# A change to a kernel

A Trainium2 kernel in raw Bass. Each change is traced through the code before it is run; then its result is given, and at the end why.

## The inputs

From the reference program:

~~~python
D_MODEL = 1024
BATCH = 1
SEQ = 2048
DEPTH = 1
DEC_BATCH = 1
DEC_SEQ = 32
PAST_LEN = 4096
CHUNK = 64
HEAD_DIM = 64
N_HEADS = 8
N_KV_HEADS = 2
GROUP = N_HEADS // N_KV_HEADS
ATTN_WIDTH = N_HEADS * HEAD_DIM
KV_WIDTH = N_KV_HEADS * HEAD_DIM
CONV_WIDTH = D_MODEL // 2
MIX_WIDTH = ATTN_WIDTH + CONV_WIDTH
IN_COLS = ATTN_WIDTH + 2 * KV_WIDTH + 2 * CONV_WIDTH
WINDOW = 128
WINDOW_CHUNKS = WINDOW // CHUNK
ROT_DIM = HEAD_DIM // 4
ROPE_THETA = 500000.0
ATTN_SCALE = HEAD_DIM ** -0.5
CONV_K = 31
FFN_CONV_K = 3
D_FF = 2816
PLE_DIM = 256
LN_EPS = 1e-5
DEEPNORM_ALPHA = (2.0 * DEPTH) ** 0.25
DEEPNORM_BETA = (8.0 * DEPTH) ** -0.25
kernel_name = 'hybrid_streaming_conformer_swa_step'
_drawn_inputs = setup_inputs
def setup_inputs(seed: int = 0) -> dict:
    key = jax.random.key(seed)
    ks = jax.random.split(key, 26)
    def nrm(k, shape, scale):
        return jax.random.normal(k, shape, jnp.float32) * scale
    return {
        'x_prompt': nrm(ks[0], (BATCH, SEQ, D_MODEL), 1.0),
        'x_sample': nrm(ks[1], (DEC_BATCH, DEC_SEQ, D_MODEL), 1.0),
        'p_prompt': nrm(ks[2], (DEPTH, BATCH, SEQ, PLE_DIM), 1.0),
        'p_sample': nrm(ks[3], (DEPTH, DEC_BATCH, DEC_SEQ, PLE_DIM), 1.0),
        'cache_attn_k': nrm(ks[4], (DEPTH, DEC_BATCH, WINDOW, N_KV_HEADS, HEAD_DIM), 1.0),
        'cache_attn_v': nrm(ks[5], (DEPTH, DEC_BATCH, WINDOW, N_KV_HEADS, HEAD_DIM), 1.0),
        'state_conv': nrm(ks[6], (DEPTH, DEC_BATCH, CONV_K - 1, CONV_WIDTH), 0.5),
        'state_ffn_conv': nrm(ks[7], (DEPTH, DEC_BATCH, FFN_CONV_K - 1, 2 * D_FF), 1.0),
        'w_in': nrm(ks[8], (DEPTH, D_MODEL, IN_COLS), D_MODEL ** -0.5),
        'attn_sinks': nrm(ks[9], (DEPTH, N_HEADS), 0.5),
        'conv_dw_w': nrm(ks[10], (DEPTH, CONV_K, CONV_WIDTH), CONV_K ** -0.5),
        'conv_dw_b': nrm(ks[11], (DEPTH, CONV_WIDTH), 0.02),
        'conv_ln_g': 1.0 + nrm(ks[12], (DEPTH, CONV_WIDTH), 0.02),
        'conv_ln_b': nrm(ks[13], (DEPTH, CONV_WIDTH), 0.02),
        'w_out': nrm(ks[14], (DEPTH, MIX_WIDTH, D_MODEL), MIX_WIDTH ** -0.5 * DEEPNORM_BETA),
        'ln1_g': 1.0 + nrm(ks[15], (DEPTH, D_MODEL), 0.02),
        'ln1_b': nrm(ks[16], (DEPTH, D_MODEL), 0.02),
        'w_up': nrm(ks[17], (DEPTH, D_MODEL, 2 * D_FF), D_MODEL ** -0.5),
        'ffn_dw_w': nrm(ks[18], (DEPTH, FFN_CONV_K, 2 * D_FF), FFN_CONV_K ** -0.5),
        'ffn_dw_b': nrm(ks[19], (DEPTH, 2 * D_FF), 0.02),
        'w_down': nrm(ks[20], (DEPTH, D_FF, D_MODEL), D_FF ** -0.5 * DEEPNORM_BETA),
        'ln2_g': 1.0 + nrm(ks[21], (DEPTH, D_MODEL), 0.02),
        'ln2_b': nrm(ks[22], (DEPTH, D_MODEL), 0.02),
        'w_pe': nrm(ks[23], (DEPTH, PLE_DIM, D_MODEL), PLE_DIM ** -0.5 * DEEPNORM_BETA),
        'w_pg': nrm(ks[24], (DEPTH, D_MODEL, D_MODEL), D_MODEL ** -0.5),
        'b_pg': nrm(ks[25], (DEPTH, D_MODEL), 0.02),
    }
def setup_inputs(seed=0):
    import zlib
    import numpy as np
    out = dict(_drawn_inputs(seed))
    spreads = {}
    factors = {'attn_sinks': 32.859,
     'conv_dw_b': 6.604,
     'conv_ln_g': 21.598,
     'conv_ln_b': 21.584,
     'ln1_g': 2.805,
     'ln1_b': 2.827,
     'ffn_dw_b': 7.32,
     'ln2_g': 7.561,
     'ln2_b': 7.76,
     'b_pg': 64.0}
    for name, (base, spread) in spreads.items():
        noise = np.random.default_rng([zlib.crc32(name.encode()), seed]).standard_normal(out[name].shape)
        drawn = base * np.exp(spread * noise) if base else spread * noise
        out[name] = jnp.asarray(drawn.astype(out[name].dtype))
    for name, factor in factors.items():
        out[name] = (out[name] * factor).astype(out[name].dtype)
    return out
~~~

## The kernel

This version passes the check below. Parts that the changes do not touch are left out, as marked.

~~~python
import numpy as np
import concourse.bass as bass
from concourse import mybir
F32 = mybir.dt.float32
F32R = mybir.dt.float32r
ALU = mybir.AluOpType
ACT = mybir.ActivationFunctionType
AX = mybir.AxisListType
P = 128
D_MODEL, SEQ, DEC, PAST = 1024, 2048, 32, 4096
CHUNK, HD, N_HEADS, N_KV, WINDOW = 64, 64, 8, 2, 128
ROT, THETA = HD // 4, 500000.0
ATTN_W, KV_W, CONV_W = N_HEADS * HD, N_KV * HD, D_MODEL // 2
CONV_K, FFN_K, D_FF, PLE = 31, 3, 2816, 256
EPS, ALPHA, SCALE = 1e-5, 2.0 ** 0.25, HD ** -0.5
TOKENS = SEQ + DEC
KB = D_MODEL // P
HB = ATTN_W // P
FB = D_FF // P
# ... lines 20 to 26 stand in the diff
GAP = LENS[LAST]
SMP = GAP + FHALO
WIDTH = LENS[:LAST] + [SMP + DEC]
WM = max(WIDTH)
# ... lines 31 to 42 stand in the diff
    PARAMS[_n] = _at
    _at += _w
PARAM_COLS = _at
GLU = list(range(2 * HB))
KVQ = list(range(2 * HB, 2 * HB + 2 + HB))
IN_K, IN_V, IN_Q = 2 * HB, 2 * HB + 1, 2 * HB + 2
LATE = [IN_K] + list(range(IN_Q, IN_Q + HB))
N_IN = IN_Q + HB
PARTS = [list(range(0, 8)), list(range(8, 16)), list(range(16, FB))]
PANEL = {"in": 0, "out": N_IN, "pg": N_IN + KB, "u": N_IN + 2 * KB, "d": N_IN + 2 * KB + 2 * FB,
# ... lines 53 to 59 stand in the diff
def plan():
    out = []
    def stage(*what):
        out.append(what)
    def mix_at(t, k):
        if k == 0:
            stage("vt", t)
        for u in range(UNITS[t]):
            for n, name in enumerate(("scores", "divide", "turn", "mixed")):
                if k == 1 + 4 * u + n:
                    stage(name, t, u)
        if k == 5 + 4 * (UNITS[t] - 1) + 1:
# ... lines 72 to 78 left out
            stage("taps", t, *taps[k])
        if k in (7, 12, 20):
            stage("conv_in", t, {7: 1, 12: 2, 20: 3}[k])
        for name, n in (("tree", 25), ("mean", 26), ("centre", 26), ("square", 27), ("sqtree", 28), ("var", 29),
# ... lines 83 to 89 stand in the diff
            c, k = left[0]
            if k == 31:
                stage("conv_in", 0, c)
            m = min(n, k)
            stage("taps", 0, c, m)
            left[0][1] -= m
# ... lines 96 to 119 stand in the diff
    stage("conv_add", 0, 3)
    stage("tree", "cln", 0)
    stage("out_half", 0)
    stage("first_mean", HB - 1, HB)
    stage("out_half", 1)
    stage("out_half", 2)
    stage("first_norm")
    stage("out_half", 3)
    stage("out_half", 4)
    stage("lo", "cln", 0)
    for i in range(NT):
        for m in range(KB):
            stage("out", i, m)
            if ("ln1", i) in RUNNING and m:
                stage("run", i, m)
        stage("tree", "ln1", i)
        fill = [("d", i - 1, 2, m) for m in range(KB)] if i else [("in", 1, g) for g in LATE]
        if 1 <= i < LAST:
            stage("x_load", i + 1)
            fill += [("in", i + 1, g) for g in GLU + KVQ]
        if 1 <= i < LAST:
# ... lines 141 to 144 left out
            if i == LAST - 1:
# ... lines 146 to 179 left out
        for k, two_groups in enumerate(slots):
# ... lines 181 to 198 left out
            if i < LAST:
                mix_at(i + 1, k)
            else:
                for name, *some in late.get(k, ()):
                    stage(name, "ln2", i - 1, *some)
    for m in range(KB):
        stage("d", LAST, 2, m)
# ... lines 206 to 208 left out
    stage("tree", "ln2", LAST)
    stage("last_norm")
    return out
PLAN = plan()
ORDER = [e for e in PLAN if e[0] in MAIN]
NUM = {e: n for n, e in enumerate(ORDER)}
DIRECT = (("ln1", 0),)
PIECED = (("cln", 0), ("ln2", LAST))
HALVES = 5
LN_NO = {e[1:]: n for n, e in enumerate([e for e in PLAN if e[0] == "tree"])}
LAST_NO = LN_NO["ln2", LAST]
LAST_ACT = 5
PIECES = [slice(k, k + 2) for k in range(0, KB, 2)]
# ... lines 222 to 228 stand in the diff
    return sum(HB if e == ("cln", 0) else len(pieces(*e)) for e in list(LN_NO)[:n])
def ready_before(t):
    return sum(len(pieces("ln1", i)) for i in range(t))
def pieces(name, t):
    return PIECES if (name, t) in RUNNING + SPREAD else [slice(0, HB if name == "cln" else KB)]
# ... lines 234 to 238 left out
def f_slot(t, j):
    return (t * (FB + PB) + j) % FS
def unit_no(t, u):
    return sum(UNITS[:t]) + u
class Chain:
    def __init__(self, eng, sem):
        self.eng, self.sem, self.n = eng, sem, 0
    def step(self, ins):
        ins.then_inc(self.sem, 1)
        self.n += 1
    def wait(self):
        self.eng.wait_ge(self.sem, self.n)
def build(nc, I, O):
    sem = nc.alloc_semaphore
    at = [-(-nc.sbuf_base // 32) * 32]
    def place(name, cols, dt=F32, offset=None):
        size = int(np.prod(cols)) * 4
        if offset is None:
            offset = at[0]
            at[0] += -(-size // 32) * 32
        return nc.alloc_sbuf_tensor_at(name, [P, *cols], dt, offset=offset)
    HW = FHALO + WM
# ... lines 261 to 263 left out
    h_raw = place("h_raw", [KB, HW], F32, offset=h_base)
    a_hi = place("a_hi", [KB, WM], F32R)
    a_lo, a_raw = [], []
    for half in range(2):
        a_base = at[0]
        a_lo.append(place(f"a_lo{half}", [HB, WM], F32R))
        a_raw.append(place(f"a_raw{half}", [HB, WM], F32, offset=a_base))
    res = place("res", [KB, WM])
# ... lines 272 to 278 stand in the diff
    f_base = at[0]
    f_lo = place("f_lo", [FS, WM], F32R)
    x1_raw = place("x1_raw", [KB, WM], F32, offset=f_base)
    g_in = place("g_in", [HB, G_COLS])
    gate = place("gate", [2, WM])
    acc = place("acc", [2, WM])
    u_base = at[0]
# ... lines 286 to 299 stand in the diff
    ident = place("ident", [P])
    mean8 = place("mean8", [P])
    mean4 = place("mean4", [P])
    h_keep = place("h_keep", [KB, FHALO])
    zero = place("zero", [HB, FHALO])
    eps = place("eps", [1])
    spare = place("spare", [1])
    smx = place("smx", [N_HEADS])
    smax = place("smax", [N_HEADS])
    snm = place("snm", [N_HEADS])
    ssk = place("ssk", [N_HEADS])
    ssum = place("ssum", [N_HEADS])
    sesk = place("sesk", [N_HEADS])
    sden = place("sden", [N_HEADS])
    sinv = place("sinv", [N_HEADS])
    assert at[0] <= nc.sbuf_usable_end, (at[0], nc.sbuf_usable_end)
    ps = nc.alloc_psum_tensor("ps", [P, 8, 512], F32)
    def prm(name, k=0):
        return par[:, PARAMS[name] + k:PARAMS[name] + k + 1]
    pe_main = sem("pe_main")
    raw_in = [sem(f"raw_in{k}") for k in range(RS)]
    w_hi_done, w_lo_done = sem("w_hi_done"), sem("w_lo_done")
    first_hi, first_lo = sem("first_hi"), sem("first_lo")
    const_in, const_set, zero_set, state_in, cache_in = (
# ... lines 324 to 330 stand in the diff
    conv_in, conv_read, conv_done, halo_done = sem("conv_in"), sem("conv_read"), sem("conv_done"), sem("halo_done")
    z_done, down_done, sig_done, ple_done, ple_added = (
        sem(n) for n in ("z_done", "down_done", "sig_done", "ple_done", "ple_added"))
    tap0_done, taps_done, silu_done, prod_done, f_hi_done, f_lo_done, kept_done = (
        sem(n) for n in ("tap0_done", "taps_done", "silu_done", "prod_done", "f_hi_done", "f_lo_done", "kept_done"))
    sum_done, mean_done, centred, sq_done, sqsum_done, var_done, std_done, scaled, affine_done = (
        sem(n) for n in ("sum_done", "mean_done", "centred", "sq_done", "sqsum_done", "var_done", "std_done", "scaled",
                         "affine_done"))
    hi_done, h_halo, h_ready, mix_lo, att_hi, att_lo = (
        sem(n) for n in ("hi_done", "h_halo", "h_ready", "mix_lo", "att_hi", "att_lo"))
    vt_done, vtok_done, mask_set, s_done, neg_max, exp_done, prob_done, turn_done, probt_done, o_done, att_done = (
        sem(n) for n in ("vt_done", "vtok_done", "mask_set", "s_done", "neg_max", "exp_done", "prob_done", "turn_done",
                         "probt_done", "o_done", "att_done"))
    end_act, end_dve = sem("end_act"), sem("end_dve")
    dve_step, act_step = sem("dve_step"), sem("act_step")
    y_out, rows_out, cache_out = sem("y_out"), sem("rows_out"), sem("cache_out")
# ... lines 347 to 353 left out
    def taken(eng, e):
# ... lines 355 to 359 left out
        elif kind == "in":
            eng.wait_ge(qk_done, t * (1 + HB) + (k - IN_V if k >= IN_Q else 0) + 1)
# ... lines 362 to 373 left out
            eng.wait_ge(ple_added, t * KB + k + 1)
    def prompt_and_sample(t, prompt_at, sample_at):
        return [(0, prompt_at, LENS[t])] + ([(SMP, sample_at, DEC)] if t == LAST else [])
    def windows(t):
# ... lines 378 to 384 stand in the diff
            return a_raw[1][:, :, 0:w], a_hi[:, HB:KB, 0:w], a_lo[1][:, :, 0:w], HB, w
        if name == "ln1":
            c = slice(FHALO, FHALO + w)
            return h_raw[:, :, c], h_hi[:, :, c], h_lo[:, :, c], KB, w
        return res[:, :, 0:w], None, None, KB, w
    with nc.Block() as block:
        @block.sync
        def _(sp):
            def load_behind(n):
# ... lines 394 to 404 stand in the diff
                        sp.dma_start(x1_raw[:, b, 0:WIDTH[1]],
                                     I["xT"].rearrange("(b p) t -> p b t", p=P)[:, b, STARTS[1]:STARTS[1] + WIDTH[1]]
                                     ).then_inc(x1_in, 16)
                if n == N_IN:
                    for m in range(XS):
                        sp.dma_start(xres[:, m, 0:WIDTH[0]], I["xT"][m * P:m * P + P, 0:WIDTH[0]]).then_inc(xres_in[m], 16)
                if n == 2 * N_IN:
                    sp.dma_start(O["ks"][:, 0:WINDOW - DEC], I["kc"][:, DEC:]).then_inc(cache_out, 16)
                    sp.dma_start(O["vs"][:, 0:WINDOW - DEC], I["vc"][:, DEC:]).then_inc(cache_out, 16)
            for n, e in enumerate(ORDER):
                if n >= RS:
                    sp.wait_ge(w_lo_done, n - RS + 1)
                if n == 1:
                    sp.wait_ge(x_in[0], 16)
                w = blocks_in(e) * P
                sp.dma_start(w_raw[:, n % RS, 0:w], I["panels"][panel_of(e), :, 0:w]).then_inc(raw_in[n % RS], 16)
                load_behind(n)
            last = LAST % 2
            sp.wait_ge(qk_done, NT * (1 + HB))
            sp.wait_ge(v_done, NT)
            sp.dma_start(O["kp"], k_ext[:, last, K_CACHE - WINDOW:K_CACHE]).then_inc(rows_out, 16)
            sp.dma_start(O["vp"], v_ext[:, last, K_CACHE - WINDOW:K_CACHE]).then_inc(rows_out, 16)
            sp.dma_start(O["ks"][:, WINDOW - DEC:], k_ext[:, last, K_SMP:K_SMP + DEC]).then_inc(rows_out, 16)
            sp.dma_start(O["vs"][:, WINDOW - DEC:], v_ext[:, last, K_SMP:K_SMP + DEC]).then_inc(rows_out, 16)
            sp.wait_ge(glu_done, NT * HB)
            sp.wait_ge(state_in, 16)
            sp.dma_start(O["glast"][:, 0], g_in[:, :, G_STATE - HALO:G_STATE]).then_inc(rows_out, 16)
            sp.dma_start(O["glast"][:, 1], g_in[:, :, G_END - HALO:G_END]).then_inc(rows_out, 16)
            sp.wait_ge(kept_done, 2 * FB)
            sp.dma_start(O["ulast"], u_last[:]).then_inc(rows_out, 16)
            y = O["yT"].rearrange("(b p) t -> p b t", p=P)
            for half in range(2):
                b = slice(HB * half, HB * half + HB)
                sp.wait_ge(end_act, LAST_ACT if half else HB)
                if half:
                    sp.wait_ge(end_dve, KB - LAST_ACT)
                for tok, c, cnt in prompt_and_sample(LAST, STARTS[LAST], SEQ):
                    sp.dma_start(y[:, b, c:c + cnt], res[:, b, tok:tok + cnt]).then_inc(y_out, 16)
            sp.wait_ge(rows_out, 7 * 16)
            sp.wait_ge(cache_out, 2 * 16)
            sp.wait_ge(y_out, 16 * (NT + 3))
        @block.gpsimd
        def _(pool):
# ... lines 448 to 455 left out
            for n, e in enumerate(ORDER):
                w = blocks_in(e) * P
                pool.wait_ge(w_hi_done if n else first_hi, n + 1)
                for half, c in enumerate((slice(0, w // 2), slice(w // 2, w))):
                    if n == 0 and half:
                        pool.wait_ge(w_hi_done, 1)
                    ins = pool.tensor_tensor(w_lo[:, n % WS, c], w_raw[:, n % RS, c], w_hi[:, n % WS, c].bitcast(F32),
# ... lines 463 to 467 left out
        def _(pe):
# ... lines 469 to 494 left out
            def out_half(m):
# ... lines 496 to 509 left out
            def group(e):
# ... lines 511 to 518 left out
                for k in range(done, len(xs)):
# ... lines 520 to 526 left out
                    mm = multiply(n, k, xs[k], out, k == 0, k == len(xs) - 1)
                mm.then_inc(pe_main, 1)
            def values_by_token(t):
# ... lines 530 to 538 left out
                for n, (c, keys) in enumerate(windows(t)):
                    mm = pe.transpose(ps[0:keys, AUX + n // 4, n % 4 * P:n % 4 * P + P], v_ext[:, t % 2, c:c + keys], ident[:])
                mm.then_inc(vt_done, 1)
            def scores(t, u):
                rows, keys, smp = unit(t, u)
                first = t == 0 and u == 0
                if u == 0:
                    pe.wait_ge(qk_done, (t + 1) * (1 + HB))
                    pe.wait_ge(vtok_done, t + 1)
                    if first:
                        pe.wait_ge(mask_set, 1)
                else:
                    pe.wait_ge(att_done, unit_no(t, u))
                for h in range(HB):
# ... lines 553 to 566 stand in the diff
                rows, keys, smp = unit(t, u)
                pe.wait_ge(prob_done, unit_no(t, u) + 1)
                for h in range(N_HEADS):
                    mm = pe.transpose(ps[0:keys, AUX + h // HB, h % HB * P:h % HB * P + rows], prob[0:rows, h, 0:keys],
                                      ident[0:rows, 0:rows])
# ... lines 572 to 583 stand in the diff
            def mean(name, t, done, arrived, b):
                ones = mean4 if name == "cln" else mean8
                if (name, t) in DIRECT:
                    sum_of_blocks(name, t, done, b, ones)
# ... lines 588 to 590 left out
            def sum_of_blocks(name, t, done, b, ones):
# ... lines 592 to 600 left out
                for k in range(nb):
                    if k == nb - 1 and name == "ln1" and done is mean_done:
                        pe.wait_ge(z_done, (t + 1) * KB)
                    mm = pe.matmul(ps[:, b, 0:w], ones[:], z[:, k, :], start=k == 0, stop=k == nb - 1)
                mm.then_inc(done, 1)
            def first_mean(lo, hi):
                w = WIDTH[0]
                if lo == 0:
                    pe.wait_ge(att_done, unit_no(0, UNITS[0]))
                pe.wait_ge(conv_done, hi)
                for c in range(lo, hi):
                    mm = pe.matmul(ps[:, AUX, 0:w], mean4[:], a_raw[1][:, c, 0:w], start=c == 0, stop=c == HB - 1)
                if hi == HB:
                    mm.then_inc(mean_done, 1)
            def first_variance():
                w = WIDTH[0]
                for c in range(HB):
                    pe.wait_ge(sq_done, c + 1)
                    mm = pe.matmul(ps[:, AUX + 1, 0:w], mean4[:], sq[:, c, 0:w], start=c == 0, stop=c == HB - 1)
                mm.then_inc(var_done, 1)
            def last_mean(m):
# ... lines 622 to 624 left out
                pe.wait_ge(down_done, (LAST * 3 + 2) * KB + m + 1)
                mm = pe.matmul(ps[:, AUX, 0:w], mean8[:], res[:, m, 0:w], start=m == 0, stop=m == KB - 1)
                if m == KB - 1:
                    mm.then_inc(mean_done, 1)
            def last_variance():
                w = WIDTH[LAST]
                for k in range(KB):
                    if k % 2 == 0:
                        pe.wait_ge(sq_done, END + k // 2 + 1)
                    mm = pe.matmul(ps[:, AUX + 1, 0:w], mean8[:], sq[:, k, 0:w], start=k == 0, stop=k == KB - 1)
# ... lines 635 to 661 left out
        def _(act):
            steps = Chain(act, act_step)
            def cast(n):
                w = blocks_in(ORDER[n]) * P
                act.wait_ge(raw_in[n % RS], 16 * (n // RS + 1))
                if n >= WS:
                    act.wait_ge(pe_main, n - WS + 1)
                act.copy(w_hi[:, n % WS, 0:w], w_raw[:, n % RS, 0:w]).then_inc(w_hi_done, 1)
            def load_x(t):
                src = I["xT"].rearrange("(b p) t -> p b t", p=P)[:, :, STARTS[t]:STARTS[t] + WIDTH[t]]
                if t:
                    computed(act, ("out", t - 1, KB - 1))
                for k in range(2):
                    act.dma_start(a_raw[k][:, :, 0:WIDTH[t]], src[:, HB * k:HB * k + HB]).then_inc(x_in[k], 16)
                if t == LAST:
                    act.wait_ge(halo_done, LAST * HB)
                    act.dma_start(g_in[:, :, G_STATE:G_SMP], I["g_state"]).then_inc(state_in, 16)
                    act.wait_ge(att_done, unit_no(LAST - 1, 0))
                    act.dma_start(k_ext[:, t % 2, K_CACHE:K_SMP], I["kc"][:, WINDOW - CHUNK:]).then_inc(cache_in, 16)
                    act.dma_start(v_ext[:, t % 2, K_CACHE:K_SMP], I["vc"][:, WINDOW - CHUNK:]).then_inc(cache_in, 16)
            def split_x(t, *halves):
# ... lines 683 to 698 stand in the diff
                    act.wait_ge(z_done, n - XS + 1)
                if m == 0 and t:
                    act.wait_ge(p_lo, t)
                act.dma_start(xres[:, n % XS, 0:WIDTH[t]], I["xT"][m * P:m * P + P, STARTS[t]:STARTS[t] + WIDTH[t]]
                              ).then_inc(xres_in[n % XS], 16)
            def take_in(e):
# ... lines 705 to 712 left out
                elif k == IN_V:
                    if t:
                        before = LENS[t - 1]
                        act.wait_ge(qk_done, (t - 1) * (1 + HB) + 1)
# ... lines 717 to 723 left out
            def conv_input(t, c):
# ... lines 725 to 733 left out
                act.copy(ps[:, CONV_BANK, 0:cols], g_in[:, c, 0:cols]).then_inc(conv_in, 1)
                if t < LAST:
                    act.wait_ge(conv_in, n + 1)
                    act.copy(g_in[:, c, 0:HALO], g_in[:, c, LENS[t]:LENS[t] + HALO]).then_inc(halo_done, 1)
            def first_tap(e):
# ... lines 739 to 742 left out
                src, n = ps[:, bank(e), :], t * FB + j
# ... lines 744 to 751 left out
                elif t == 0:
                    act.wait_ge(qk_done, 2 * (1 + HB))
                if j == 0 and 0 < t < LAST:
                    act.wait_ge(qk_done, (t + 2) * (1 + HB))
# ... lines 756 to 762 left out
            def f_high(t, j):
# ... lines 764 to 766 left out
                act.copy(f_hi[:, f_slot(t, j), 0:WIDTH[t]], ps[:, bank(("u", t, 2 * j + 1)), 0:WIDTH[t]]).then_inc(f_hi_done, 1)
# ... lines 768 to 775 left out
            def load_p(t):
                for k in range(PB):
                    act.wait_ge(z_done, (t + 1) * KB)
                    act.dma_start(xres[:, k, 0:WIDTH[t]],
                                  I["pT"][k * P:k * P + P, STARTS[t]:STARTS[t] + WIDTH[t]]).then_inc(p_in, 16)
            def split_p(t):
                act.wait_ge(p_in, 16 * PB * (t + 1))
                for k in range(PB):
                    slot_read(t * (FB + PB) + FB + k - FS)
                    ins = act.copy(f_hi[:, f_slot(t, FB + k), 0:WIDTH[t]], xres[:, k, 0:WIDTH[t]])
                ins.then_inc(p_hi, 1)
            def ple_gate(e):
                _, t, m = e
                n = t * KB + m
                computed(act, e)
                if n >= 2:
                    act.wait_ge(ple_done, n - 1)
                act.activation(gate[:, n % 2, 0:WIDTH[t]], ps[:, bank(e), 0:WIDTH[t]], ACT.Sigmoid, bias=prm("b_pg", m)
# ... lines 794 to 804 stand in the diff
                act.wait_ge(neg_max, unit_no(t, u) + 1)
                act.activation(sesk[0:rows], ssk[0:rows], ACT.Exp)
                for h in range(N_HEADS):
                    ins = act.activation(prob[0:rows, h, 0:keys], ps[0:rows, AUX + h // HB, h % HB * P:h % HB * P + keys],
                                         ACT.Exp, bias=snm[0:rows, h:h + 1], scale=SCALE, accum_out=ssum[0:rows, h:h + 1])
                ins.then_inc(exp_done, 1)
            def take_turned(t, u):
                rows, keys, smp = unit(t, u)
                act.wait_ge(turn_done, unit_no(t, u) + 1)
                for b in range(2):
                    ins = act.copy(prob_t[0:keys, HB * b:HB * b + HB, 0:rows],
                                   ps[0:keys, AUX + b, :].rearrange("p (h q) -> p h q", h=HB)[:, :, 0:rows])
                ins.then_inc(probt_done, 1)
            def take_mixed(t, u):
                rows, keys, smp = unit(t, u)
                act.wait_ge(o_done, unit_no(t, u) + 1)
                if u == 0:
                    computed(act, ("in", t, N_IN - 1))
                    if t == LAST:
                        act.copy(a_raw[0][:, :, GAP:SMP], zero[:])
                if smp:
# ... lines 826 to 833 stand in the diff
                act.copy(a_hi[:, 0:HB, 0:WIDTH[t]], a_raw[0][:, :, 0:WIDTH[t]]).then_inc(att_hi, 1)
            def squares(name, t):
                z, hi, lo, nb, w = ln_of(name, t)
                for n, b in enumerate(pieces(name, t)):
                    act.wait_ge(centred, signals(LN_NO[name, t]) + n + 1)
                    act.activation(sq[:, b, 0:w], z[:, b, :], ACT.Square).then_inc(sq_done, 1)
            def load_functions(func):
                steps.wait()
                steps.step(act.activation(spare[:, 0:1], eps[:, 0:1], func))
            def root(name, t):
# ... lines 844 to 847 left out
                act.activation(ps[:, AUX + 1, 0:w], ps[:, AUX + 1, 0:w], ACT.Sqrt, bias=eps[:, 0:1]).then_inc(std_done, 1)
            def high(name, t):
                z, hi, lo, nb, w = ln_of(name, t)
                act.wait_ge(affine_done, signals(LN_NO[name, t]) + 1)
                act.copy(hi, z).then_inc(hi_done, 1)
            def affine(name, t, *some):
# ... lines 854 to 858 left out
                parts = pieces(name, t)
                for n in some or range(len(parts)):
# ... lines 861 to 866 left out
                    if (name, t) in RUNNING:
                        act.wait_ge(affine_done, before + n + 1)
                        act.copy(hi[:, b, :], z[:, b, :]).then_inc(hi_done, 1)
                if name != "ln2" or n < len(parts) - 1:
                    return
                act.wait_ge(affine_done, before + len(parts))
                y = O["yT"].rearrange("(b p) t -> p b t", p=P)
                act.dma_start(y[:, :, STARTS[t]:STARTS[t] + LENS[t]], res[:, :, 0:LENS[t]]).then_inc(y_out, 16)
            def first_norm():
# ... lines 876 to 883 left out
                for c in range(HB):
# ... lines 885 to 888 left out
                    act.copy(a_hi[:, HB + c, 0:w], r).then_inc(hi_done, 1)
            def last_norm():
# ... lines 891 to 896 left out
                act.activation(ps[:, AUX + 1, 0:w], ps[:, AUX + 1, 0:w], ACT.Sqrt, bias=eps[:, 0:1]).then_inc(std_done, 1)
# ... lines 898 to 907 left out
            act.copy(w_hi[:, 0, 0:w], w_raw[:, 0, 0:w]).then_inc(first_hi, 1)
            split_x(0, 0)
            act.copy(w_hi[:, 0, w:2 * w], w_raw[:, 0, w:2 * w]).then_inc(w_hi_done, 1)
# ... lines 911 to 913 left out
            for e in PLAN:
                what = e[0]
                if what in MAIN:
# ... lines 917 to 924 left out
                    if e == ("in", 0, N_IN - 1):
                        act.wait_ge(const_in, 16 * CONSTS)
                        act.wait_ge(zero_set, 1)
                        act.copy(h_lo[:, :, 0:FHALO], h_keep[:])
                        act.copy(h_hi[:, :, 0:FHALO], h_keep[:]).then_inc(h_halo, 1)
                    if what == "out" and e[2] + XS < KB:
                        load_xres(e[1], e[2] + XS)
# ... lines 932 to 938 stand in the diff
                    for m in range(XS):
                        load_xres(e[1], m)
                elif what == "conv_in":
# ... lines 942 to 950 left out
                elif what == "vt":
                    tokens_of_values(e[1])
                elif what == "scores":
# ... lines 954 to 969 left out
                    high(*e[1:])
                elif what == "first_norm":
                    first_norm()
# ... lines 973 to 986 stand in the diff
                            ins.then_inc(x_lo, 1)
                ins.then_inc(x_lo, 1)
            def take_in(e, now=False):
                _, t, k = e
                w, src = WIDTH[t], ps[:, bank(e), :]
                if k < IN_K and k % 2:
# ... lines 993 to 997 left out
                    for tok, col, cnt in prompt_and_sample(t, HALO, G_SMP):
                        ins = dve.tensor_tensor(g_in[:, c, col:col + cnt], src[:, tok:tok + cnt],
                                                gate[:, n % 2, tok:tok + cnt], ALU.mult)
                    ins.then_inc(glu_done, 1)
                elif k >= IN_K and k != IN_V and (t != 1 or now):
# ... lines 1003 to 1018 stand in the diff
                    ins.then_inc(qk_done, 1)
            def take_out(e):
                _, t, m = e
                w, n = WIDTH[t], t * KB + m
                computed(dve, e)
                if m == 0 and t:
                    before = WIDTH[t - 1]
                    own.step(dve.tensor_copy(h_lo[:, :, 0:FHALO], h_lo[:, :, before:before + FHALO]))
                    own.wait()
                    dve.tensor_copy(h_hi[:, :, 0:FHALO], h_hi[:, :, before:before + FHALO]).then_inc(h_halo, 1)
                    dve.wait_ge(h_halo, t + 1)
                dve.wait_ge(xres_in[n % XS], 16 * (n // XS + 1))
                dve.scalar_tensor_tensor(h_raw[:, m, FHALO:FHALO + w], xres[:, n % XS, 0:w], ALPHA, ps[:, bank(e), 0:w],
                                         ALU.mult, ALU.add).then_inc(z_done, 1)
            def later_taps(e):
                _, t, b = e
                w, half, n = WIDTH[t], b % 2, t * FB + b // 2
                blk, src, dst = PARAMS["ffn_w"] + 4 * b, ps[:, bank(e), :], u_out[:, n % 2, half, 0:w]
                dve.wait_ge(tap0_done, t * 2 * FB + b + 1)
                own.step(dve.scalar_tensor_tensor(dst, src[:, 1:1 + w], par[:, blk + 1:blk + 2], dst, ALU.mult, ALU.add))
                own.wait()
                dve.scalar_tensor_tensor(dst, src[:, 2:2 + w], par[:, blk + 2:blk + 3], dst, ALU.mult, ALU.add
                                         ).then_inc(taps_done, 1)
            def product(t, j):
# ... lines 1043 to 1046 left out
                dve.tensor_tensor(both, both, u_out[:, n % 2, 1, 0:w], ALU.mult).then_inc(prod_done, 1)
            def f_low(t, j):
                n, w, s = t * FB + j, WIDTH[t], f_slot(t, j)
                dve.wait_ge(f_hi_done, n + 1)
                dve.tensor_tensor(f_lo[:, s, 0:w], ps[:, bank(("u", t, 2 * j + 1)), 0:w], f_hi[:, s, 0:w].bitcast(F32),
                                  ALU.subtract).then_inc(f_lo_done, 1)
            def split_p(t):
                dve.wait_ge(p_hi, t + 1)
                for k in range(PB):
                    s, w = f_slot(t, FB + k), WIDTH[t]
                    ins = dve.tensor_tensor(f_lo[:, s, 0:w], xres[:, k, 0:w], f_hi[:, s, 0:w].bitcast(F32), ALU.subtract)
# ... lines 1058 to 1088 left out
            def taps(t, c, count):
                n, w = t * HB + c, G_SMP - HALO + DEC if t == LAST else WIDTH[t]
                both = (res[:, 2 * c, :], res[:, 2 * c + 1, :]) if t == 0 else (acc[:, 0, :], acc[:, 1, :])
                first = len(marks)
                if first == 0:
                    dve.wait_ge(conv_in, n + 1)
                for k in range(first, first + count):
# ... lines 1096 to 1099 left out
                    dst, src = both[k % 2][:, 0:w], ps[:, CONV_BANK, k:k + w]
                    cw = prm("conv_w", c * CONV_K + k)
                    if k >= 2:
                        dve.wait_ge(dve_step, marks[k - 2])
                        ins = dve.scalar_tensor_tensor(dst, src, cw, dst, ALU.mult, ALU.add)
# ... lines 1105 to 1115 left out
            def convolved(t, c):
# ... lines 1117 to 1123 left out
                for tok, col, cnt in prompt_and_sample(t, 0, G_SMP - HALO):
                    ins = dve.tensor_tensor(a_raw[1][:, c, tok:tok + cnt], odd[:, col:col + cnt], even[:, col:col + cnt], ALU.add)
# ... lines 1126 to 1129 left out
            def maxima(t, u):
                rows, keys, smp = unit(t, u)
# ... lines 1132 to 1135 left out
                src = ps[0:rows, AUX:AUX + 2, :].rearrange("p b (h k) -> p (b h) k", h=HB)[:, :, 0:keys]
# ... lines 1137 to 1143 left out
            def divide(t, u):
                rows, keys, smp = unit(t, u)
# ... lines 1146 to 1158 left out
            def tree(src, nb, w, done):
                while nb > 1:
                    nb //= 2
                    ins = dve.tensor_tensor(sq[:, 0:nb, 0:w], src[:, 0:nb, :], src[:, nb:2 * nb, :], ALU.add)
                    src = sq[:, :, 0:w]
# ... lines 1164 to 1188 left out
            def running_sum(t, m):
# ... lines 1190 to 1196 left out
                ins = dve.tensor_tensor(total, h_raw[:, 0, c] if m == 1 else total, h_raw[:, m, c], ALU.add)
# ... lines 1198 to 1207 left out
            def scale(name, t, *some):
                z, hi, lo, nb, w = ln_of(name, t)
                std = ps[:, AUX + 1, 0:w]
                parts = pieces(name, t)
# ... lines 1212 to 1226 left out
            def first_norm():
# ... lines 1228 to 1237 left out
                for c in range(HB):
                    z = a_raw[1][:, c, 0:w]
                    dve.tensor_tensor(z, z, std, ALU.mult).then_inc(scaled, 1)
# ... lines 1241 to 1244 left out
            def last_norm():
# ... lines 1246 to 1254 left out
                own.wait()
                dve.wait_ge(centred, END + len(PIECES))
                for b in PIECES:
                    z = res[:, b, 0:w]
                    dve.tensor_tensor(z, z, std.unsqueeze(1).broadcast_to([P, 2, w]), ALU.mult).then_inc(scaled, 1)
                dve.wait_ge(scaled, END + len(PIECES))
                for k in range(LAST_ACT, KB):
                    r = res[:, k, 0:w]
                    dve.tensor_scalar(r, r, prm("ln2_g", k), prm("ln2_b", k), ALU.mult, ALU.add).then_inc(end_dve, 1)
            split_x(0)
            dve.wait_ge(const_in, 16 * CONSTS)
            for e in PLAN:
# ... lines 1267 to 1275 left out
                elif what == "d":
                    take_down(e)
                elif what == "pe":
                    take_ple(e)
# ... lines 1280 to 1286 stand in the diff
                    convolved(*e[1:])
                elif what == "vt" and e[1] == 0:
                    dve.wait_ge(vtok_done, 1)
                    for b in range(2):
                        ins = dve.memset(ps[0:CHUNK, AUX + b, :].rearrange("p (h k) -> p h k", h=HB)[:, :, 0:CHUNK], NEG)
# ... lines 1292 to 1298 left out
                elif what == "scores":
# ... lines 1300 to 1326 left out
def panels_of(w_in, w_out, w_pg, w_pe, w_up, w_down):
# ... lines 1328 to 1333 left out
    rows = np.concatenate(heads + [np.arange(CONV_W) + ATTN_W])
# ... lines 1335 to 1343 left out
def tables():
# ... lines 1345 to 1348 left out
    cos, sin = np.ones((P, TOKENS), np.float32), np.zeros((P, TOKENS), np.float32)
# ... lines 1350 to 1358 left out
def kernel(**inputs):
# ... lines 1360 to 1363 left out
    cos, sin = tables()
# ... lines 1365 to 1383 left out
    ins = {k: nc.dram_tensor(f"in_{k}", v.shape, mybir.dt.from_np(v.dtype), kind="ExternalInput").ap() for k, v in arrays.items()}
# ... lines 1385 to 1390 left out
    rows = lambda t: t.T.reshape(1, 1, WINDOW, N_KV, HD)
# ... lines 1392 to 1395 left out
~~~

## The check

Each version is built for the chip and then run in the instruction-level simulator with its race detector on. The run must end, and the outputs must be finite and agree with the reference within bounds. A version can fail by a data race, a semaphore race, a deadlock, NaN or inf, wrong values, a read of memory that it has not written, or a refusal by the build. The simulator fills memory that was never written with NaN and refuses most reads of bytes that still belong to an earlier tile.

## Change 1, to the kernel above

~~~diff
--- before.py
+++ after.py
@@ -20,7 +20,7 @@
 PB = PLE // P
 HALO, FHALO = CONV_K - 1, FFN_K - 1
 NEG = -1e30
-LENS = [256, 384, 384, 384, 384, 256]
+LENS = [384, 448, 448, 448, 320]
 NT = len(LENS)
 LAST = NT - 1
 STARTS = [sum(LENS[:t]) for t in range(NT)]
@@ -31,12 +31,12 @@
 COLS = SEQ + FHALO + DEC
 K_CACHE = CHUNK + GAP
 K_SMP = K_CACHE + CHUNK
-K_COLS = CHUNK + WM
+K_COLS = max(CHUNK + WM, K_SMP + DEC)
 G_STATE = HALO + GAP
 G_SMP = G_STATE + HALO
 G_END = G_SMP + DEC
 G_COLS = HALO + WM
-UNITS = [n // P for n in LENS[:LAST]] + [LENS[LAST] // P + 1]
+UNITS = [-(-n // P) for n in LENS[:LAST]] + [-(-LENS[LAST] // P) + 1]
 PARAMS, _at = {}, 0
 for _n, _w in (("conv_w", HB * CONV_K), ("conv_b", HB), ("cln_g", HB), ("cln_b", HB), ("ln1_g", KB), ("ln1_b", KB),
                ("ln2_g", KB), ("ln2_b", KB), ("b_pg", KB), ("sinks", N_HEADS), ("ffn_w", 2 * FB * 4)):
@@ -53,7 +53,7 @@
          "pe": N_IN + 2 * KB + 2 * FB + 3 * KB}
 PANELS = PANEL["pe"] + KB
 MAIN = ("in", "out", "u", "d", "pg", "pe")
-MB, WS, RS, FS, XS = 5, 5, 3, 9, 3
+MB, WS, RS, FS, XS = 5, 4, 3, 9, 2
 CONV_BANK, AUX = 5, 6
 RUNNING = (("ln1", LAST),)
 SPREAD = (("ln2", LAST - 1),)
@@ -83,7 +83,6 @@
                         ("root", 29), ("scale", 30), ("affine", 31), ("high", 31), ("lo", 32)):
             if k == n:
                 stage(name, "cln", t)
-    head_taps = {1: 7, 2: 7, 3: 6, 4: 7, 5: 6, 6: 7, 7: 5, 8: 3, 9: 1, 10: 2, 11: 2, 12: 2, 13: 2}
     left = [[0, 31], [1, 31], [2, 31], [3, 31]]
     def first_taps(n):
         while n and left:
@@ -96,24 +95,29 @@
             n -= m
             if not left[0][1]:
                 left.pop(0)
-    for g in GLU + KVQ:
+    first = GLU[:4] + KVQ + GLU[4:]
+    head_taps = [0, 6, 7, 6, 2, 7, 2, 2, 2, 2, 7, 6, 5, 2]
+    ahead = {10: [("vt", 0)], 12: [("scores", 0, 0)]}
+    after = {11: [("x_split", 1, 0)], 12: [("x_split", 1, 1), ("x_low", 1, 0)], 13: [("x_low", 1, 1), ("divide", 0, 0)]}
+    for n, g in enumerate(first):
+        for what in ahead.get(n, ()):
+            stage(*what)
         stage("in", 0, g)
-        first_taps(head_taps.get(g, 0))
-        if g == 7:
-            stage("x_split", 1)
-        if g == IN_V:
-            stage("x_low", 1)
-    ahead = {0: [("vt", 0)], 1: [("scores", 0, 0)], 4: [("turn", 0, 0)], 5: [("mixed", 0, 0)], 6: [("scores", 0, 1)]}
-    after = {2: [("divide", 0, 0)], 3: [("conv_add", 0, 0), ("conv_add", 0, 1)], 7: [("divide", 0, 1), ("conv_add", 0, 2)],
-             8: [("turn", 0, 1)]}
+        for what in after.get(n, ()):
+            stage(*what)
+        first_taps(head_taps[n])
+    ahead = {1: [("turn", 0, 0)], 2: [("mixed", 0, 0)], 3: [("scores", 0, 1)], 5: [("turn", 0, 1)], 6: [("mixed", 0, 1)],
+             7: [("scores", 0, 2)]}
+    after = {1: [("table", 1)], 3: [("conv_add", 0, 0), ("conv_add", 0, 1)], 4: [("divide", 0, 1)],
+             7: [("conv_add", 0, 2)], 8: [("divide", 0, 2), ("turn", 0, 2)]}
     for n, g in enumerate(GLU + [IN_V]):
         for what in ahead.get(n, ()):
             stage(*what)
         stage("in", 1, g)
         for what in after.get(n, ()):
             stage(*what)
-        first_taps((9, 5, 9, 9, 11, 7, 11, 6, 0)[n])
-    stage("mixed", 0, 1)
+        first_taps((9, 8, 9, 4, 6, 9, 9, 4, 0)[n])
+    stage("mixed", 0, 2)
     stage("first_mean", 0, HB - 1)
     stage("att_split", 0)
     first_taps(1000)
@@ -222,7 +226,7 @@
 GROUPS = len(ORDER)
 assert len(NUM) == GROUPS == NT * PANELS
 def cast_behind(n):
-    return min(n + (4 if n < 6 else WS if n < 8 else WS + 1), GROUPS)
+    return min(n + (WS - 1 if n < 6 else WS if n < 8 else WS + 1), GROUPS)
 SUM_NO = {e: n for n, e in enumerate([e for e in LN_NO if e not in DIRECT + PIECED])}
 assert LN_NO["cln", 0] == 0
 def signals(n):
@@ -272,7 +276,7 @@
     w_raw = place("w_raw", [RS, 1024])
     w_hi = place("w_hi", [WS, 1024], F32R)
     w_lo = place("w_lo", [WS, 1024], F32R)
-    q = place("q", [2, HB, WM])
+    q = place("q", [HB, WM])
     k_ext = place("k_ext", [2, K_COLS])
     v_ext = place("v_ext", [2, K_COLS])
     f_hi = place("f_hi", [FS, WM], F32R)
@@ -286,14 +290,14 @@
     u_out = place("u_out", [2, 2, WM])
     turned = place("turned", [2, WM], offset=u_base)
     xres = place("xres", [XS, WM])
-    cos = place("cos", [2, WM])
-    sin = place("sin", [2, WM])
+    cos = place("cos", [WM])
+    sin = place("sin", [WM])
     sq_base = at[0]
     sq = place("sq", [KB, WM])
     prob = place("prob", [N_HEADS, P], offset=sq_base)
     prob_t = place("prob_t", [N_HEADS, P], offset=sq_base + N_HEADS * P * 4)
-    v_tok = place("v_tok", [6, P], offset=sq_base + 2 * N_HEADS * P * 4)
-    assert (2 * N_HEADS + 6) * P <= KB * WM
+    v_tok = place("v_tok", [8, P], offset=sq_base + 2 * N_HEADS * P * 4)
+    assert (2 * N_HEADS + 8) * P <= KB * WM
     par = place("par", [PARAM_COLS])
     u_state = place("u_state", [2 * FB, FHALO])
     u_last = place("u_last", [2, 2 * FB, FHALO])
@@ -324,7 +328,7 @@
         sem(n) for n in ("const_in", "const_set", "zero_set", "state_in", "cache_in"))
     x_in = [sem("x_in0"), sem("x_in1")]
     x1_in, x_hi, x_lo = sem("x1_in"), sem("x_hi"), sem("x_lo")
-    table_in = [sem("table_in0"), sem("table_in1")]
+    table_in = sem("table_in")
     xres_in = [sem(f"xres_in{k}") for k in range(XS)]
     p_in, p_hi, p_lo = sem("p_in"), sem("p_hi"), sem("p_lo")
     gate_done, glu_done, qk_done, v_done = (sem(n) for n in ("gate_done", "glu_done", "qk_done", "v_done"))
@@ -378,7 +382,7 @@
         return [(CHUNK * c, P) for c in range(LENS[t] // CHUNK)] + ([(K_CACHE, CHUNK + DEC)] if t == LAST else [])
     def unit(t, u):
         smp = t == LAST and u == UNITS[t] - 1
-        return (DEC, CHUNK + DEC, True) if smp else (P, P, False)
+        return (DEC, CHUNK + DEC, True) if smp else (min(P, LENS[t] - u * P), P, False)
     def ln_of(name, t):
         w = WIDTH[t]
         if name == "cln":
@@ -394,11 +398,9 @@
                 if n == RS - 1:
                     for name, dst in (("par", par[:]), ("ident", ident[:]), ("u_state", u_state[:])):
                         sp.dma_start(dst, I[name]).then_inc(const_in, 16)
-                for t, after in ((0, 4), (1, 10)):
-                    if n == after:
-                        c = slice(STARTS[t], STARTS[t] + WIDTH[t])
-                        sp.dma_start(cos[:, t, 0:WIDTH[t]], I["cos"][:, c]).then_inc(table_in[t], 16)
-                        sp.dma_start(sin[:, t, 0:WIDTH[t]], I["sin"][:, c]).then_inc(table_in[t], 16)
+                if n == RS:
+                    sp.dma_start(cos[:, 0:WIDTH[0]], I["cos"][:, 0:WIDTH[0]]).then_inc(table_in, 16)
+                    sp.dma_start(sin[:, 0:WIDTH[0]], I["sin"][:, 0:WIDTH[0]]).then_inc(table_in, 16)
                 for half, after in ((0, 6), (1, 8)):
                     if n == after:
                         b = slice(HB * half, HB * half + HB)
@@ -553,14 +555,14 @@
                     for kv in range(N_KV):
                         r = slice(HD * kv, HD * kv + HD)
                         if smp:
-                            mm = pe.matmul(ps[0:DEC, AUX + kv, h * P:h * P + keys], q[r, t % 2, h, SMP:SMP + DEC],
+                            mm = pe.matmul(ps[0:DEC, AUX + kv, h * P:h * P + keys], q[r, h, SMP:SMP + DEC],
                                            k_ext[r, t % 2, K_CACHE:K_CACHE + keys], start=True, stop=True)
                             continue
-                        for ab in range(2):
+                        for ab in range(rows // CHUNK):
                             none = CHUNK if first and ab == 0 else 0
                             c = u * P + ab * CHUNK
                             mm = pe.matmul(ps[CHUNK * ab:CHUNK * ab + CHUNK, AUX + kv, h * P + none:(h + 1) * P],
-                                           q[r, t % 2, h, c:c + CHUNK], k_ext[r, t % 2, c + none:c + P],
+                                           q[r, h, c:c + CHUNK], k_ext[r, t % 2, c + none:c + P],
                                            start=True, stop=True)
                 mm.then_inc(s_done, 1)
             def turn(t, u):
@@ -572,12 +574,13 @@
                 mm.then_inc(turn_done, 1)
             def mixed(t, u):
                 rows, keys, smp = unit(t, u)
-                n = DEC if smp else CHUNK
+                n = min(rows, CHUNK)
+                window = LENS[t] // CHUNK if smp else 2 * u
                 pe.wait_ge(probt_done, unit_no(t, u) + 1)
                 for kv in range(N_KV):
-                    for ab in range(1 if smp else 2):
+                    for ab in range(rows // n):
                         mm = pe.matmul(ps[HD * kv:HD * kv + HD, AUX, ab * HB * CHUNK:ab * HB * CHUNK + HB * n],
-                                       v_tok[0:keys, 2 * u + ab, HD * kv:HD * kv + HD],
+                                       v_tok[0:keys, window + ab, HD * kv:HD * kv + HD],
                                        prob_t[0:keys, HB * kv:HB * kv + HB, CHUNK * ab:CHUNK * ab + n],
                                        start=True, stop=True)
                 mm.then_inc(o_done, 1)
@@ -683,16 +686,18 @@
                 w = WIDTH[t]
                 if t == 1:
                     act.wait_ge(x1_in, 32)
-                    act.copy(f_hi[:, 0:KB, 0:w], x1_raw[:, :, 0:w]).then_inc(x_hi, 1)
+                    for k in halves:
+                        b = slice(HB * k, HB * k + HB)
+                        act.copy(f_hi[:, b, 0:w], x1_raw[:, b, 0:w]).then_inc(x_hi, 1)
                 else:
                     for k in halves or range(2):
                         act.wait_ge(x_in[k], 16 * max(1, t))
                         act.copy(a_hi[:, HB * k:HB * k + HB, 0:w], a_raw[k][:, :, 0:w]).then_inc(x_hi, 1)
             def load_table(t):
                 w = WIDTH[t]
-                act.wait_ge(qk_done, (t - 1) * (1 + HB))
-                act.dma_start(cos[:, t % 2, 0:w], I["cos"][:, STARTS[t]:STARTS[t] + w]).then_inc(table_in[t % 2], 16)
-                act.dma_start(sin[:, t % 2, 0:w], I["sin"][:, STARTS[t]:STARTS[t] + w]).then_inc(table_in[t % 2], 16)
+                act.wait_ge(qk_done, t * (1 + HB))
+                act.dma_start(cos[:, 0:w], I["cos"][:, STARTS[t]:STARTS[t] + w]).then_inc(table_in, 16)
+                act.dma_start(sin[:, 0:w], I["sin"][:, STARTS[t]:STARTS[t] + w]).then_inc(table_in, 16)
             def load_xres(t, m):
                 n = t * KB + m
                 if n >= XS:
@@ -794,11 +799,13 @@
                                ).then_inc(sig_done, 1)
             def tokens_of_values(t):
                 act.wait_ge(vt_done, t + 1)
-                n = len(windows(t))
+                n = LENS[t] // CHUNK
                 ins = act.copy(v_tok[:, 0:4, :], ps[:, AUX, :].rearrange("p (c d) -> p c d", c=4))
                 if n > 4:
-                    keys = windows(t)[-1][1]
-                    ins = act.copy(v_tok[0:keys, 4:n, :], ps[0:keys, AUX + 1, 0:(n - 4) * P].rearrange("p (c d) -> p c d", d=P))
+                    ins = act.copy(v_tok[:, 4:n, :], ps[:, AUX + 1, 0:(n - 4) * P].rearrange("p (c d) -> p c d", d=P))
+                if t == LAST:
+                    keys = CHUNK + DEC
+                    ins = act.copy(v_tok[0:keys, n, :], ps[0:keys, AUX + n // 4, n % 4 * P:n % 4 * P + P])
                 ins.then_inc(vtok_done, 1)
             def exps(t, u):
                 rows, keys, smp = unit(t, u)
@@ -826,8 +833,8 @@
                     src = ps[:, AUX, 0:HB * DEC].rearrange("p (b q) -> p b q", b=HB)
                     dst = a_raw[0][:, :, SMP:SMP + DEC]
                 else:
-                    src = ps[:, AUX, :].rearrange("p (a b q) -> p a b q", a=2, b=HB)
-                    dst = a_raw[0][:, :, u * P:u * P + P].rearrange("p b (a q) -> p a b q", a=2)
+                    src = ps[:, AUX, 0:HB * rows].rearrange("p (a b q) -> p a b q", b=HB, q=CHUNK)
+                    dst = a_raw[0][:, :, u * P:u * P + rows].rearrange("p b (a q) -> p a b q", q=CHUNK)
                 act.copy(dst, src).then_inc(att_done, 1)
             def split_attention(t):
                 act.wait_ge(att_done, unit_no(t, UNITS[t]))
@@ -932,7 +939,7 @@
                 elif what == "x_load":
                     load_x(e[1])
                 elif what == "x_split":
-                    split_x(e[1])
+                    split_x(*e[1:])
                 elif what == "table":
                     load_table(e[1])
                 elif what == "xres":
@@ -973,14 +980,18 @@
         @block.vector
         def _(dve):
             own = Chain(dve, dve_step)
-            def split_x(t):
+            def split_x(t, *halves):
                 w = WIDTH[t]
                 if t == 1:
-                    dve.wait_ge(x_hi, 3)
-                    ins = dve.tensor_tensor(f_lo[:, 0:KB, 0:w], x1_raw[:, :, 0:w], f_hi[:, 0:KB, 0:w].bitcast(F32), ALU.subtract)
+                    for k in halves:
+                        b = slice(HB * k, HB * k + HB)
+                        dve.wait_ge(x_hi, 3 + k)
+                        ins = dve.tensor_tensor(f_lo[:, b, 0:w], x1_raw[:, b, 0:w], f_hi[:, b, 0:w].bitcast(F32), ALU.subtract)
+                    if halves[-1] == 0:
+                        return
                 else:
                     for k in range(2):
-                        dve.wait_ge(x_hi, (2 * t if t else 1) + k)
+                        dve.wait_ge(x_hi, 2 * t + 1 + k)
                         ins = dve.tensor_tensor(a_lo[k][:, :, 0:w], a_raw[k][:, :, 0:w],
                                                 a_hi[:, HB * k:HB * k + HB, 0:w].bitcast(F32), ALU.subtract)
                         if t == 0 and k == 0:
@@ -1003,16 +1014,18 @@
                     j = k - IN_V if k >= IN_Q else 0
                     n = t * (1 + HB) + j
                     if j == 0:
-                        dve.wait_ge(table_in[t % 2], 32 * (t // 2 + 1))
+                        dve.wait_ge(table_in, 32 * (t + 1))
                         parts = [(tok, cnt, k_ext[:, t % 2, c:c + cnt]) for tok, c, cnt in prompt_and_sample(t, CHUNK, K_SMP)]
                     else:
-                        parts = [(0, w, q[:, t % 2, j - 1, 0:w])]
+                        parts = [(0, w, q[:, j - 1, 0:w])]
+                        if t and j == 1:
+                            dve.wait_ge(att_done, unit_no(t, 0))
                     computed(dve, e)
                     tmp = turned[:, n % 2, 0:w]
                     own.step(dve.stream_shuffle(tmp, src[:, 0:w], SHUFFLE))
                     own.wait()
-                    own.step(dve.tensor_tensor(src[:, 0:w], src[:, 0:w], cos[:, t % 2, 0:w], ALU.mult))
-                    own.step(dve.tensor_tensor(tmp, tmp, sin[:, t % 2, 0:w], ALU.mult))
+                    own.step(dve.tensor_tensor(src[:, 0:w], src[:, 0:w], cos[:, 0:w], ALU.mult))
+                    own.step(dve.tensor_tensor(tmp, tmp, sin[:, 0:w], ALU.mult))
                     own.wait()
                     for tok, cnt, dst in parts:
                         ins = dve.tensor_tensor(dst, src[:, tok:tok + cnt], tmp[:, tok:tok + cnt], ALU.add)
@@ -1280,7 +1293,7 @@
                 elif what == "res_low":
                     add_low(e[1])
                 elif what == "x_low":
-                    split_x(e[1])
+                    split_x(*e[1:])
                 elif what == "taps":
                     taps(*e[1:])
                 elif what == "conv_add":
~~~

### Trace

1. The hunks, in order:
   - LENS: five tiles.
   - K_COLS and UNITS: new formulas.
   - WS 5→4, XS 3→2.
   - First-tile PLAN reordered, with new tap counts and a third attention unit.
   - `cast_behind`: constants.
   - `q`, `cos`, `sin`: one buffer each. `v_tok`: 8 slots.
   - `table_in`: one semaphore.
   - `unit`: rows may be 64.
   - `sp`: only the tile 0 table.
   - scores, mixed, take_mixed, tokens_of_values: half units.
   - split_x: by halves for tile 1, with new `x_hi` counts.
   - load_table: wait raised.
   - take_in: waits `att_done` before writing `q`.

2. Sizes. LENS sums to 2048. LAST=4, GAP=320, SMP=322, the last width is 354 and WM=448. STARTS[4]+354 = 1728+354 = 2082 = COLS. A conv bank row needs 30+448=478 and an up-projection row 450, both at most 512. K_CACHE=384, K_SMP=448, K_COLS=max(512,480)=512. The last window of a 448 tile is 384:512, which fits exactly. G_STATE=350, G_SMP=380, G_END=412, G_COLS=478.

3. Does SBUF fit? In bytes per partition:
   - two h tensors of 14400 (their lines are left out; `h_raw` lies over one): 28800
   - `a_hi` 14336, the `a_lo` pair 14336, `res` 14336: 71808
   - `w_raw` 12288, `w_hi` and `w_lo` 16384 each: 116864
   - `q` 7168, `k_ext` and `v_ext` 8192: 132224
   - `f_hi` and `f_lo` 32256: 164480
   - `g_in` 7648, `gate` and `acc` 7168: 179296
   - `u_out` 7168, `xres` 3584, `cos` and `sin` 3584, `sq` 14336: 207968
   - `par` 1440, `u_state` and `u_last` 1056, three matrices 1536: 212000
   - `h_keep` 64, `zero`, `eps` and `spare` 96, eight statistics 256: 212416

   The Trainium skill (SBUF page) gives about 208 KiB usable, 212992, so 576 bytes remain. That is narrow, but it fits for a small base. The alias assert is (16+8)*128=3072 ≤ 3584.

4. Half units. UNITS=[3,4,4,4,4]. For t=1, u=3, rows=64: scores runs ab=0 only, c=384, keys 384:512. Turn writes 64 columns per head. Mixed has n=64, one pass and window 6. Seven windows exist, so slot 6 is written by `v_tok[:, 4:n]` with n=7. take_mixed reads 256 columns and writes 384:448. On the last tile u=2 has rows 64, window 4, destination 256:320. The sample u=3 uses window 320//64=5, copied separately with 96 keys from AUX+1, column 128, where the transpose n=5 put it. Could uninitialised partitions 96 to 127 be read? The copy is limited to `0:keys`, so no.

5. Tap schedule. The head counts sum to 56: block 0 takes 31 and block 1 takes 25. Block 1's GLU groups are at positions 2 and 3, and its input is staged at position 7. The tile 1 counts sum to 58. Block 1 ends at trip 0; block 2 takes 3, 8, 9, 4, 6 and 1, ending at trip 5; block 3 takes 8, 9 and 4, then 10 afterwards. Adds for blocks 0 and 1 come at trip 3 and for block 2 after trip 7, each once its taps are done. Does tile 1 GLU overwrite `g_in` too early? Block 3's input copy is staged at trip 5 and its tile 1 product at trip 7; block 2's are at trips 0 and 5. The plan order is safe; the product's own wait is left out.

6. N_IN-1 is no longer the last input group of tile 0. take_mixed waits `computed(act, ("in", t, N_IN - 1))`, now position 9, yet it writes `a_raw[0]`, which lies over `a_lo[0]`, read by GLU groups up to position 13. Is this a race? mixed(0,0) is staged before trip 2 of tile 1. ACT waits `o_done`, raised by a later matmul on PE, and the Trainium skill (tensor engine page) states that matmuls complete in program order. In addition, the ("in",1,0) take on ACT precedes it. For `a_raw[1]` the DVE product of ("in",1,1) needs a PE group beyond 13 before conv_add at trip 3. The order holds.

7. `x_hi`: tile 0 gives 1 and 2, tile 1 gives 3 and 4, tile 2 gives 5 and 6. The DVE waits are 1+k, 3+k and 2t+1+k, which match. `x_lo`: tile 1's half 0 returns without an increment and half 1 gives one, so the total stays as before. `f_lo` lies over `x1_raw` element for element, so a half-wise in-place subtraction does not touch the other half. ACT waits for 32, both loads, first.

8. Tables. `load_table(1)` waits `qk_done` 5, so every tile 0 reader is finished. It adds 32 and the reader waits 64; the former reader already waited 32, so two tiles' increments never mix. Later table stages are on left-out lines. With a wait of t*5 they need tile t-1's Q done, which for tile 1 first_tap demands during tile 0's FFN (`2 * (1 + HB)`).

9. Single `q`. Tile 1, j=1 waits att_done unit_no(1,0)=3, meaning all scores of tile 0. mixed(0,2) is staged before first_mean, and the deferred takes come later, so no cycle appears. For t=2 the wait is 7, met because mix_at(1) runs in iteration 0. `k_ext` remains double, and tile 4's cache load waits att_done 11, after tile 2 is finished.

10. XS=2. Block n loads slot n%2 after z_done n-1, as in `n - XS + 1`; the arrival count is 16*(n//2+1). PB=2 still fits in `xres`, and block 0 waits `p_lo`. WS=4: at n≥8 casts reach n+4, needing pe_main n+1, the group already computed. For n<6 they reach n+2, and PE always has its next panel. No cycle.

11. Attention order in tile 0: vt at position 10 (V at 5), scores at 12 (Q ends at 9), divide after 13, turn at trip 1, mixed at 2, scores 1 at 3, divide after 4, turn 5, mixed 6, scores 2 at 7, then divide, turn, mixed. Each PE wait on `att_done` comes after the producing stage. Later mixes end at k=16 with att_split at 18, before the cln tree at 25 reuses `sq`. The output count is 4+4=8=NT+3.

12. No step ends in a fault. The riskiest new access is take_mixed's write over `a_lo[0]`, closed by `act.wait_ge(o_done, unit_no(t, u) + 1)` and PE order. What remains is the thin SBUF margin and the left-out table stages. The forecast is a pass.

Verdict before the run: it passes the check (chance of passing: 82 in 100).

### Result

The version deadlocked.

~~~text
DeadlockException: Deadlock detected!
simulate(): machine quiescent with 18 timeline(s) still parked — deadlock:
  core 0 I-1284: parked on SemWait { wait: SyncWait { sync_type: semaphore, id: 104, ant_name: Some("w_hi_done"), wait_mode: sem_ge_imm, wait_value: Some(28), wait_reg: None }, receive_overhead_ns: 35 }
  core 0 I-16674: parked on SemWait { wait: SyncWait { sync_type: semaphore, id: 100, ant_name: Some("pe_main"), wait_mode: sem_ge_imm, wait_value: Some(24), wait_reg: None }, receive_overhead_ns: 8 }
  core 0 I-170: parked on SemWait { wait: SyncWait { sync_type: semaphore, id: 105, ant_name: Some("w_lo_done"), wait_mode: sem_ge_imm, wait_value: Some(28), wait_reg: None }, receive_overhead_ns: 0 }
[cut]
~~~

## Trying a fix

The message is cut before any PE line. The Pool's `w_hi_done` 28 is its wait for group 27; `sp`'s `w_lo_done` 28 is `n - RS + 1` at n=30. The `pe_main` 24 wait is likely ACT's `cast(27)`, with `n - WS + 1`. Tile 0 has 14 input groups and tile 1 nine before the output projection, so ("out", 0, 0) is group 23. `out_half` 0 to 4 need groups 23 to 27, and all five stay unfinished until the `out` stages behind them. With WS=4, group 27 needs group 23's slot, so PE likely waits in `out_half(4)` for a panel that group 23 must release. WS 5→4 set this off; step 10 overlooked the halves. At most WS halves may be open. Restoring WS=5 would exceed SBUF, so drop the fifth half and match `HALVES`.

~~~diff
--- before.py
+++ after.py
@@ -130,5 +130,4 @@
     stage("first_norm")
     stage("out_half", 3)
-    stage("out_half", 4)
     stage("lo", "cln", 0)
     for i in range(NT):
@@ -219,5 +218,5 @@
 DIRECT = (("ln1", 0),)
 PIECED = (("cln", 0), ("ln2", LAST))
-HALVES = 5
+HALVES = 4
 LN_NO = {e[1:]: n for n, e in enumerate([e for e in PLAN if e[0] == "tree"])}
 LAST_NO = LN_NO["ln2", LAST]
~~~

Groups 23 to 26 fill the four slots, and their casts need only `pe_main` 23. PE can then finish group 23 after the `lo` stage, which frees the slot for group 27. Group 27 becomes an ordinary whole group in its usual bank. The left-out body of `group` likely takes its `done` count from `HALVES`; if it uses another constant, the patch could fail. No memory is added. Later tiles have not been shown to run, so a hidden second fault remains possible. Chance of passing: 76 in 100.

The patched version passed the check.

The run confirms that four open halves fit the slot ring and that the check finds no second fault; the patched version was not run on a chip. The patch cures the fault. It gives up one half projection issued ahead of the `lo` stage. The try guessed at the left-out body of `group`. Its account of the wait also rests on the left-out body of `out_half` and on a PE line that the message cuts off; the passing run, which drops only the fifth half, bears it out. Nothing printed ties `HALVES` or the staged list to `WS`, so an assertion there is worth adding.

## Why change 1 failed

Groups started and left unfinished on the in-order PE queue may not outnumber the weight slots, because a slot is refilled only after its group has raised `pe_main`. The rule comes from the code's own waits and counts, so a chip would hang too (not run). Before the change five slots met five halves: the cast of group 27 waited for 23 completed groups, which group 22 supplied.

The trace in hindsight. Step 10 failed: "at n≥8 casts reach n+4, needing pe_main n+1, the group already computed", then "No cycle". It assumed that each group on PE ends, and increments `pe_main`, before the next begins. No step visited the `out_half` stages, which break that: they stand in the printed kernel as unchanged lines outside the diff, as does `HALVES = 5`. Setting those beside `MB, WS, RS, FS, XS = 5, 4, 3, 9, 2` would have shown the cycle before the run.

Step 12 repeated the error with "No step ends in a fault", and named only the `a_lo[0]` overlay, the SBUF margin and the left-out table stages as risks. Step 3's total of 212416 bytes recounts correctly, and so do step 5's 56 and 58 taps.

To carry over. When a change shrinks a slot ring whose slots are freed by a group-complete semaphore, or opens more groups over it, count the most groups that the plan holds open at once, including half-finished ones in unchanged lines, and evaluate the reuse wait for the last of them.
